# A change to a kernel

A Trainium2 kernel in raw Bass. Each change is traced through the code before it is run; then its result is given, and at the end why.

## The inputs

From the reference program:

~~~python
D_MODEL = 1024
BATCH = 1
SEQ = 256
DEPTH = 2
DEC_BATCH = 8
DEC_SEQ = 4
PAST_LEN = 1024
PAGE_SIZE = 128
N_EVEN = (DEPTH + 1) // 2
N_ODD = DEPTH // 2
HD_A = 64
D_A = D_MODEL // 2
H_A = D_A // HD_A
MOBA_BLOCK = 256
MOBA_TOPK = 3
Q_CHUNK = 16
N_BUCKETS = 32
MAX_DISTANCE = 128
C_CONV = D_MODEL // 2
CONV_W = 31
D_IN_EVEN = 3 * D_A + 2 * C_CONV
D_MIX_EVEN = D_A + C_CONV
D_GM = D_MODEL
GM_CHUNK = 128
G_C = 8
CG = D_GM // G_C
N_MEM = 256
H_X = 4
HD_X = D_MODEL // H_X
N_EXPERTS = 16
N_GROUPS = 4
EPG = N_EXPERTS // N_GROUPS
TOP_K = 2
D_FF = 512
ALPHA = (2 * DEPTH) ** 0.25
BETA = (8 * DEPTH) ** -0.25
LN_EPS = 1e-5
kernel_name = 'hybrid_moba_conv_gmlp_moe_decoder_step'
~~~

The reference program's inputs, by name, type and shape:

~~~text
x_prompt: float32 [1, 256, 1024]
x_sample: float32 [8, 4, 1024]
cache_k: float32 [1, 80, 128, 8, 64]
cache_v: float32 [1, 80, 128, 8, 64]
state_conv: float32 [1, 8, 30, 512]
cache_mem_k: float32 [2, 8, 256, 4, 256]
cache_mem_v: float32 [2, 8, 256, 4, 256]
page_table: int32 [8, 8]
mem_prompt: float32 [1, 256, 1024]
rel_bias: float32 [32, 8]
w_in_even: float32 [1, 1024, 2560]
conv_w: float32 [1, 31, 512]
conv_b: float32 [1, 512]
conv_ln_g: float32 [1, 512]
conv_ln_b: float32 [1, 512]
w_out_even: float32 [1, 1024, 1024]
w_in_odd: float32 [1, 1024, 2048]
sgu_ln_g: float32 [1, 1024]
sgu_ln_b: float32 [1, 1024]
sgu_w: float32 [1, 8, 128, 128]
sgu_b: float32 [1, 8, 128]
w_out_odd: float32 [1, 1024, 1024]
w_xq: float32 [2, 1024, 1024]
w_xkv: float32 [2, 1024, 2048]
w_xo: float32 [2, 1024, 1024]
w_router: float32 [1024, 16]
router_bias: float32 [16]
w_exp_gate: float32 [2, 16, 1024, 512]
w_exp_up: float32 [2, 16, 1024, 512]
w_exp_down: float32 [2, 16, 512, 1024]
ln_g: float32 [2, 3, 1024]
ln_b: float32 [2, 3, 1024]
~~~

## The kernel

This version passes the check below. Parts that the changes do not touch are left out, as marked.

~~~python
from contextlib import ExitStack
import numpy as np
import concourse.bass as bass
from concourse import mybir
ALU = mybir.AluOpType
ACT = mybir.ActivationFunctionType
X = mybir.AxisListType.X
F32 = mybir.dt.float32
I32 = mybir.dt.int32
BF16 = mybir.dt.bfloat16
P = 128
D = 1024
SEQ = 256
DB, DS = 8, 4
NTOK = SEQ + DB * DS
S0 = SEQ
DEPTH = 2
PAST, PAGE = 1024, 128
NPAGE = PAST // PAGE
# ... lines 20 to 22 left out
NB_BUCKET, MAXDIST = 32, 128
NMEM, HX, HDX = 256, 4, 256
NE, NG, EPG, DFF = 16, 4, 4, 512
FT = D // P
ALPHA = (2 * DEPTH) ** 0.25
# ... lines 28 to 30 left out
SLOTS = 6
KSTEPS, XSTEPS = 16, 8
PROMPT_SCORES_AFTER, PROMPT_VALUES_AFTER, MEMORY_VALUES_AFTER = 1, 10, 5
# ... lines 34 to 45 stand in the diff
def bucket(n):
    n = np.maximum(n, 0)
    half = NB_BUCKET // 2
    nf = np.maximum(n, 1).astype(np.float32)
# ... lines 50 to 52 left out
def shape_constants():
    c = np.zeros((P, NCONST), np.float32)
    c[:, C_ID:C_ID + P] = np.eye(P)
    row = np.arange(P)
# ... lines 57 to 67 left out
    c[:, C_ONCE:C_ONCE + 48] = 1
    c[32:, C_ONCE + 32:C_ONCE + 48] = 0
    c[:, C_LIMIT:C_LIMIT + NFURTHER] = CAP * np.arange(1, NFURTHER + 1) + 0.5
    c[:, C_PLACE:C_PLACE + NE] = CAP * np.arange(NE)
# ... lines 72 to 77 stand in the diff
        t[32 * j + bucket(n)[n >= 0], T_OH4 + np.arange(380)[n >= 0]] = 1
        k = np.arange(PAST)
# ... lines 80 to 84 left out
def unit_order():
# ... lines 86 to 89 left out
    for l in range(DEPTH):
# ... lines 91 to 96 left out
        u += [("memK", l, g, h) for g in range(2) for h in range(2)]
        u += [("memV", l, g, t) for g in range(2) for t in range(2)]
# ... lines 99 to 105 stand in the diff
def tile_order():
    t = []
    def add(stage, n, owners):
        t.extend((stage, i, owners[i % len(owners)]) for i in range(n))
# ... lines 110 to 150 left out
    for l in range(DEPTH):
# ... lines 152 to 190 left out
        if l + 1 < DEPTH:
            t.append((f"mk{l + 1}", 0, "s"))
        add(f"router{l}", 1, "s")
        add(f"xtok{l}", 6, "s")
# ... lines 195 to 201 stand in the diff
    return t
PTPO = [("pt", 0), ("pt", 1), ("pt", 2), ("pt", 3), ("po", 0), ("pt", 4), ("pt", 5), ("po", 1),
        ("pt", 6), ("pt", 7), ("po", 2), ("po", 3)]
XPTPO = [("xpt", 0), ("xpt", 1), ("xpo", 0), ("xpt", 2), ("xpo", 1), ("xpt", 3), ("xpo", 2), ("xpo", 3)]
def build(nc, x_prompt, x_sample, cache_k, cache_v, state_conv, cache_mem_k, cache_mem_v, page_table,
# ... lines 207 to 212 left out
    UIDX = {u: i for i, u in enumerate(units)}
# ... lines 214 to 218 left out
    for o in OWNER:
        FILLED.append(FILLED[-1] + (o != "-"))
        for k in "vs":
            CUM[k].append(CUM[k][-1] + (o == k))
    with ExitStack() as ctx:
        def sb(name, shape, dt=F32):
            return ctx.enter_context(nc.sbuf_tensor(name, shape, dt))
# ... lines 226 to 235 stand in the diff
        parT = sb("parT", [P, FT, 14])
        cparT = sb("cparT", [P, 4, 34])
        wrt = sb("wrt", [P, FT, NE])
        rbias = sb("rbias", [P, NE])
# ... lines 240 to 244 left out
        psS = ctx.enter_context(nc.psum_tensor("psS", [P, 2, 512], F32))
        psN = ctx.enter_context(nc.psum_tensor("psN", [P, 512], F32))
        psV = ctx.enter_context(nc.psum_tensor("psV", [P, 512], F32))
        def view(off, *shape):
            n = int(np.prod(shape))
            v = arena[:, off:off + n]
            if len(shape) == 2:
                return v.rearrange("p (a b) -> p a b", b=shape[1])
# ... lines 253 to 260 stand in the diff
        prow = view(1536, 1024)
        crow = view(2560, 512)
# ... lines 263 to 267 left out
        xtok = view(7168, 3, 1024)
# ... lines 269 to 294 left out
        PX = view(8192, 8, 256)
        XPT = view(10240, 2, 512)
# ... lines 297 to 306 stand in the diff
        PICK = view(11664, 3, NE)
        MORE = view(11712, NE)
        BASE = view(11728, NE)
        SCAN = view(11744, NE)
        ROW = view(11760, 2, 3)
        WT = view(11766, 2, 3)
        IDX = arena[:, 11772:11778].bitcast(I32).rearrange("p (a b) -> p a b", b=3)
# ... lines 314 to 316 left out
        STEPI, LASTI = arena[:, 11812:11844].bitcast(I32), arena[:, 11844:11845].bitcast(I32)
        STATS = view(11848, 3, 2, 6)
        MV = view(11884, 3, 2)
        VE, SD, RS, NM = (view(11890 + 3 * i, 3) for i in range(4))
        ones = view(11904, P)
# ... lines 322 to 332 stand in the diff
        vT = view(0, 8, NTOK)
# ... lines 334 to 338 left out
        rows_of = [P, P, DB * DS]
        def dram(name, *shape):
            return nc.dram_tensor(name, shape, F32, kind="Internal").ap()
        by_slot = dram("by_slot", NROW, D)
        unit_in = [sem(f"unit_in{i}") for i in range(SLOTS)]
        values_used = sem("values_used")
        acc_full = sem("acc_full")
# ... lines 346 to 383 left out
        mem_in = [sem(f"mem_in{l}") for l in range(DEPTH)]
        qx_ready = sem("qx_ready")
# ... lines 386 to 401 stand in the diff
        norm_ready = sem("token_norm_ready")
# ... lines 403 to 406 left out
        y_left = sem("y_left")
# ... lines 408 to 413 stand in the diff
                self.h = sem(f"{tag}_h")
                self.turned = sem(f"{tag}_h_turned")
                self.ht = sem(f"{tag}_ht")
                self.down = sem(f"{tag}_down")
# ... lines 418 to 425 stand in the diff
        out_even = sem("out_even")
        out_mem = sem("out_mem")
# ... lines 428 to 431 left out
        def slot_rows(c):
            return bass.ds(nc.s_assert_within(CAP * c, 0, NROW - CAP,
                                              skip_runtime_bounds_check_because="there are at most NCHUNK chunks"), CAP)
        def ACC(stage, i):
            return acc[:, TIDX[stage, i] % NACC, :]
        def full(eng, stage, i):
            eng.wait_ge(acc_full, FILLED[TIDX[stage, i] + 1])
# ... lines 439 to 441 left out
        def bank_free(pe, stage, i):
            n = TIDX[stage, i] - NACC
            while n >= 0 and OWNER[n] == "-":
                n -= NACC
            if n >= 0:
                pe.wait_ge(*emptied_by(n))
        def evacuated(eng, stage, i):
            eng.wait_ge(*emptied_by(TIDX[stage, i]))
        def two_banks(stage, i):
            b = TIDX[stage, i] % NACC
            return acc[:, b - 1:b + 1, :]
        def owned(who, stage, n):
# ... lines 454 to 466 stand in the diff
            return 8 * turn_of(nth)
        READER = {("in_even", 0): ("q", 3), ("in_even", 1): ("k", 3), ("in_even", 2): ("v", 2),
# ... lines 469 to 484 left out
        def slot_free(sp, u):
            if u < SLOTS:
# ... lines 487 to 493 stand in the diff
                full(sp, *READER[k])
        block = ctx.enter_context(nc.Block())
        @block.sync
        def _(sp):
            sp.dma_start(xtok[:, 0:2, :], x_prompt[0].rearrange("(t p) d -> p t d", p=P)).then_inc(in_x, 16)
            sp.dma_start(xtok[0:32, 2, :], x_sample.rearrange("b s d -> (b s) d")).then_inc(in_x, 16)
            sp.dma_start(pages[:, :], page_table.rearrange("(a b) n -> a (b n)", a=1)).then_inc(in_pages, 16)
            def mat(w, n):
                return w[:, 512 * n:512 * n + 512].rearrange("(k p) n -> p k n", p=P)
            def load(u, dst8):
                kind = units[u]
                s = unit_in[u % SLOTS]
                if kind[0] in "KV":
                    cache = cache_k if kind[0] == "K" else cache_v
                    _, g, c = kind
                    for b4 in range(4):
                        for t in range(2):
                            at = (4 * g + b4) * NPAGE + 2 * c + t
                            page = sp.value_load(pages[0:1, at:at + 1], min_val=0, max_val=NPHYS - 1)
                            sp.dma_start(dst8[:, 2 * b4 + t, :],
                                         cache[0, bass.ds(page, 1)].rearrange("a t h d -> (a t) (h d)")).then_inc(s, 16)
                    return
                if kind[0] == "memK":
                    _, l, g, h = kind
                    d4 = slot(u).rearrange("p (b t n) -> p b t n", b=4, t=2)
                    for b4 in range(4):
                        rows = cache_mem_k[l, 4 * g + b4].rearrange("(t p) h d -> p t (h d)", p=P)
                        sp.dma_start(d4[:, b4], rows[:, :, 512 * h:512 * h + 512]).then_inc(s, 16)
                    return
                if kind[0] == "memV":
                    _, l, g, t = kind
                    d4 = slot(u).rearrange("p (b n) -> p b n", b=4)
                    for b4 in range(4):
                        rows = cache_mem_v[l, 4 * g + b4].rearrange("(t p) h d -> p t (h d)", p=P)
                        sp.dma_start(d4[:, b4], rows[:, t, :]).then_inc(s, 16)
# ... lines 529 to 533 left out
                else:
                    _, l, n = kind
                    src = mat({"out": (w_out_even, w_out_odd)[l][0], "xkv": w_xkv[l], "xq": w_xq[l],
                               "xo": w_xo[l]}[kind[0]], n)
                sp.dma_start(dst8, src).then_inc(s, 16)
            u = 0
            while u < len(units):
                if units[u] == ("K", 0, 0):
                    sp.wait_ge(in_pages, 16)
                if u == UIDX["V", 0, 0] + SLOTS:
                    sp.wait_ge(kt_read, KSTEPS)
                    sp.dma_start(memtok[0], mem_prompt[0].rearrange("(t p) d -> p t d", p=P)).then_inc(mem_in[0], 16)
                if units[u][0] != "moe":
                    slot_free(sp, u)
                    load(u, slot(u).rearrange("p (k n) -> p k n", k=8))
# ... lines 549 to 578 stand in the diff
                return pe.matmul(out, lhsT, rhs, start=first, stop=last)
            def project(stage, u, rhs, j0, ready=None, cols=NTOK, order=tuple(range(8))):
                W = slot(u).rearrange("p (k n) -> p k n", k=8)
                arrived(pe, u)
                for j in range(4):
# ... lines 584 to 589 left out
                    last.then_inc(acc_full, 1)
            def mean_tile(stage, zz, w1, n, ready):
# ... lines 592 to 595 left out
                last.then_inc(acc_full, 1)
            pe.wait_ge(in_const, 16)
            pe.wait_ge(in_x, 32)
            for i in range(8):
# ... lines 600 to 603 left out
                last.then_inc(acc_full, 1)
# ... lines 605 to 609 left out
            W = slot(2).rearrange("p (k n) -> p k n", k=8)
# ... lines 611 to 658 left out
            def turn_keys(i):
# ... lines 660 to 663 left out
                for b4 in range(4):
                    bank_free(pe, "kt", 4 * i + b4)
                    for f in range(2):
                        for t in range(2):
                            at = P * (2 * fp + f)
# ... lines 669 to 806 left out
            def cross(l):
# ... lines 808 to 825 left out
                def turn_keys(i):
# ... lines 827 to 830 left out
                    for b4 in range(4):
                        bank_free(pe, f"xkt{l}", 4 * i + b4)
                        for f in range(2):
                            for t in range(2):
                                at = P * (2 * fp + f)
# ... lines 836 to 870 left out
                def prompt_values():
                    pe.wait_ge(probs, 3 + (DEPTH + 1) * l + 1)
                    for s, i in XPTPO:
# ... lines 874 to 888 left out
                        last.then_inc(acc_full, 1)
# ... lines 890 to 905 left out
                for i in range(4):
# ... lines 907 to 912 left out
                    last.then_inc(acc_full, 1)
                if l + 1 < DEPTH:
                    memory_turned(l + 1)
# ... lines 916 to 941 stand in the diff
                bank_free(pe, f"router{l}", 0)
                for t, r in enumerate(rows_of):
# ... lines 944 to 948 left out
                last.then_inc(acc_full, 1)
                for i in range(6):
                    t, half = i // 2, i % 2
# ... lines 952 to 955 left out
                    last.then_inc(acc_full, 1)
# ... lines 957 to 960 left out
                for t in (3, 0, 1, 2):
                    for s_ in range(min(t + 1, 3)):
                        last = mm(R[:, NE * t:NE * t + NE], cst[:, C_BEFORE:C_BEFORE + P] if s_ == t else ones,
                                  MASK[:, s_, :], s_ == 0, s_ == min(t, 2))
# ... lines 965 to 1020 stand in the diff
                        bank_free(pe, f"xf{l}", f)
                        for t, r in enumerate(rows_of):
# ... lines 1023 to 1025 left out
                        last.then_inc(acc_full, 1)
            for l in range(DEPTH):
                if l:
# ... lines 1029 to 1033 left out
                    mean_tile("vvar", mixT, ones_d[:, :], 8, lambda k: pe.wait_ge(sq_v, k // 2 + 1))
                    pe.wait_ge(w_masked, 1)
                    for i in range(2):
# ... lines 1037 to 1039 left out
                        last.then_inc(acc_full, 1)
# ... lines 1041 to 1045 left out
                    last.then_inc(acc_full, 1)
                    for i in range(6):
                        t, half = i // 2, i % 2
                        n = P if t < 2 else 32
                        bank_free(pe, "vtok", i)
                        for f in range(4):
                            if i < 2:
                                pe.wait_ge(vn_ready, 4 * half + f + 1)
                            last = pe.transpose(ACC("vtok", i)[0:n, P * f:P * f + P],
                                                vT[:, 4 * half + f, P * t:P * t + n], ident)
                        last.then_inc(acc_full, 1)
# ... lines 1057 to 1080 left out
        def evac(eng, who, stage, n, body):
            for i in owned(who, stage, n):
                full(eng, stage, i)
                body(i, ACC(stage, i)).then_inc(emptied[who], 1)
# ... lines 1085 to 1092 left out
        def common(eng, who):
            copy, scale = copier(eng, who), scaler(eng, who)
            def rows(i):
                return P if i < 2 else 32
            def xkt(l, i):
                for n in (4 * i + 1, 4 * i + 3):
# ... lines 1099 to 1101 left out
                    if l == 0 and i == 0:
                        eng.wait_ge(slots_zero, 16 * NXT)
                    if 8 * l + i >= 2:
                        eng.wait_ge(xk_read, 8 * l + max(i - 1, 0))
                    copy(MKT[l][i % 2][:, n % 4 - 1:n % 4 + 1, :], two_banks(f"xkt{l}", n)).then_inc(emptied[who], 1)
            def kt(i, between=lambda n: None):
                for n in (4 * i + 1, 4 * i + 3):
# ... lines 1109 to 1111 left out
                    copy(KT[:, i % 2, n % 4 - 1:n % 4 + 1, :], two_banks("kt", n)).then_inc(emptied[who], 1)
# ... lines 1113 to 1115 left out
            return dict(
# ... lines 1117 to 1130 left out
                mk=lambda l: evac(eng, who, f"mk{l}", 4, lambda i, a: copy(
# ... lines 1132 to 1135 left out
                mktok=lambda l: cnew_left(l) or evac(eng, who, f"mktok{l}", 4, lambda i, a: copy(
                    mktok[l][:, i // 2, 512 * (i % 2):512 * (i % 2) + 512], a)),
                xq=lambda l: evac(eng, who, f"xq{l}", 8, lambda i, a: scale(qT[:, i, :], a[:, 0:NTOK], HDX ** -0.5)),
# ... lines 1139 to 1147 stand in the diff
        def sample_rows(eng, who, g):
            copy = copier(eng, who)
            full(eng, f"pvt{g}", 0)
# ... lines 1151 to 1157 left out
            ins.then_inc(emptied[who], 1)
        def ptpo(eng, who, table, l=None):
            copy = copier(eng, who)
            for s, i in table:
# ... lines 1162 to 1178 left out
                ins.then_inc(emptied[who], 1)
        @block.vector
        def _(dve):
            steps = [0]
            def link(ins):
                steps[0] += 1
                ins.then_inc(dve_step, 1)
                dve.wait_ge(dve_step, steps[0])
# ... lines 1187 to 1338 left out
            for l in range(DEPTH):
# ... lines 1340 to 1391 left out
                dve.tensor_tensor(PX, PX, st[:, 48:56].unsqueeze(2).to_broadcast([P, 8, 256]), ALU.mult).then_inc(probs, 1)
# ... lines 1393 to 1401 left out
                def mem_rows(g):
                    dve.wait_ge(values_used, 8 + 4 * l + 2 * g + 2)
                    dve.tensor_copy(XPV[:, 1, :], psN[:, :]).then_inc(xpv_ready, 1)
# ... lines 1405 to 1424 left out
                if l + 1 < DEPTH:
                    cm["memT"](l + 1)
# ... lines 1427 to 1432 stand in the diff
                sc, sel, cmp_ = RT[:, 48:96], RT[:, 96:144], RT[:, 144:336]
# ... lines 1434 to 1473 left out
                dve.tensor_tensor(POS, R[:, 0:48].rearrange("p (t e) -> p t e", t=3),
                                  BASE.unsqueeze(1).to_broadcast([P, 3, NE]), ALU.add).then_inc(emptied["v"], 1)
                evacuated(dve, f"rank{l}", 0)
                link(dve.tensor_tensor(POS, POS, MASK, ALU.mult))
# ... lines 1478 to 1492 stand in the diff
                link(dve.reciprocal(mx, mx))
                link(dve.tensor_tensor(COMB, tmp.rearrange("p (t e) -> p t e", t=3),
                                       mx.unsqueeze(2).to_broadcast([P, 3, NE]), ALU.mult))
                for pick in range(2):
# ... lines 1497 to 1528 stand in the diff
                    dve.wait_ge(gathered[t], 32 * (l + 1))
                    link(dve.scalar_tensor_tensor(out=YA[0:r, t, :], in0=YA[0:r, t, :], scalar=WT[0:r, 0, t:t + 1],
                                                  in1=XTOK[0:r, t, :], op0=ALU.mult, op1=ALU.add))
# ... lines 1532 to 1563 left out
        def _(act):
# ... lines 1565 to 1635 left out
            for f in range(4):
                act.wait_ge(scl_c, f + 1)
                act.activation(mixT[:, 4 + f, :], mixT[:, 4 + f, :], ACT.Silu, bias=cparT[:, f, 33:34],
                               scale=cparT[:, f, 32:33]).then_inc(cv_ready, 1)
# ... lines 1640 to 1652 left out
            def norm_rows(l, t):
                r = rows_of[t]
                act.wait_ge(norm_ready, 3 * l + t + 1)
                act.activation(YA[0:r, t, :], YA[0:r, t, :], ACT.Identity, bias=NM[0:r, t:t + 1],
                               scale=RS[0:r, t:t + 1]).then_inc(normed, 1)
            for l in range(DEPTH):
# ... lines 1659 to 1697 left out
                def mem_rows(g):
                    act.wait_ge(values_used, 8 + 4 * l + 2 * g + 2)
                    act.activation(XPV[:, 0, :], psV[:, :], ACT.Copy).then_inc(xpv_ready, 1)
# ... lines 1701 to 1717 left out
                    .then_inc(emptied["s"], 1)
# ... lines 1719 to 1742 stand in the diff
                    act.wait_ge(var_ready, 3 * l + t + 1)
                    act.activation(SD[0:r, t:t + 1], VE[0:r, t:t + 1], ACT.Sqrt).then_inc(sd_ready, 1)
                    if l + 1 < DEPTH and t == 0:
# ... lines 1746 to 1751 left out
                if l + 1 < DEPTH:
                    evac(act, "s", f"xf{l}", 8, lambda f, a: act.activation(
                        xT[:, f, :], a[:, 0:NTOK], ACT.Identity, bias=parT[:, f, 3 * l + 8:3 * l + 9],
                        scale=parT[:, f, 3 * l + 2:3 * l + 3]))
        @block.gpsimd
        def _(pool):
# ... lines 1758 to 1767 left out
            pool.dma_start(rbias[:, :], router_bias.rearrange("(a e) -> a e", a=1).to_broadcast([P, NE])).then_inc(in_misc, 16)
            pool.dma_start(tab, table).then_inc(in_table, 16)
# ... lines 1770 to 1806 left out
            for l in range(DEPTH):
# ... lines 1808 to 1810 left out
                if l == 0:
# ... lines 1812 to 1815 left out
                    for n in range(NXT):
                        r = min(P, NROW - P * n)
                        pool.dma_start(by_slot[P * n:P * n + r], NOUGHT[0:r]).then_inc(slots_zero, 16)
                    full(pool, "xpo0", 3)
                    pool.dma_start(memtok[1], mem_prompt[0].rearrange("(t p) d -> p t d", p=P)).then_inc(mem_in[1], 16)
                for i in range(4):
# ... lines 1822 to 1848 stand in the diff
                    for pick, to in ((0, YA), (1, YB)):
                        pool.indirect_dma_start(to[0:r, t, :], None, by_slot,
                                                bass.IndirectOffsetOnAxis(IDX[0:r, pick, t:t + 1], 0)).then_inc(gathered[t], 16)
                if l == 0:
# ... lines 1853 to 1860 left out
                    pool.tensor_copy(W4R, W4.unsqueeze(2).to_broadcast([DS, 8, DB, DS])).then_inc(w_masked, 1)
# ... lines 1862 to 1876 left out
            pool.wait_ge(out_mem, 32 * DEPTH)
# ... lines 1878 to 1884 left out
def kernel(**inputs):
# ... lines 1886 to 1892 left out
    for name in _INS + list(consts):
        a = _np.ascontiguousarray(inputs[name] if name in inputs else consts[name])
        arrays[f"in_{name}"] = a
        args.append(nc.dram_tensor(f"in_{name}", a.shape, _mybir.dt.from_np(a.dtype), kind="ExternalInput").ap())
    for i, shape in enumerate(_OUTS):
        args.append(nc.dram_tensor(f"out_{i}", shape, _mybir.dt.float32, kind="ExternalOutput").ap())
# ... lines 1899 to 1901 left out
~~~

## The check

Each version is built for the chip and then run in the instruction-level simulator with its race detector on. The run must end, and the outputs must be finite and agree with the reference within bounds. A version can fail by a data race, a semaphore race, a deadlock, NaN or inf, wrong values, a read of memory that it has not written, or a refusal by the build. The simulator fills memory that was never written with NaN and refuses most reads of bytes that still belong to an earlier tile. The race detector takes semaphore waits and drains, with what follows from them, as order. Queue order serves between TensorE's matmuls and transposes, except in the row-tile case below; on another engine it does not order a compute instruction's write after an earlier compute instruction's read, whatever the distance. It also counts as data races, when nothing orders them, two engines on one PSUM bank and 32-partition quadrant, reads included; two matmuls from different row tiles of one tiling mode into one bank and quadrant; and two Pool instructions in which different Q7 cores both read or both write the same 16 partitions, the cores being counted from each operand's start partition. A wait on an engine's compute instruction covers its earlier compute instructions. Most reads of SBUF or PSUM bytes last written under another tensor's name are refused, padding included.

## Change 1, to the kernel above

~~~diff
--- before.py
+++ after.py
@@ -34,12 +34,13 @@
 UNIT = 8 * 512
 NACC = 4
 C_ID, C_OWN, C_IDX, C_FIRST, C_TRI = 0, 128, 192, 196, 200
-C_BEFORE, C_ONCE, C_LIMIT, C_PLACE, C_BLOCK, C_REP = 216, 344, 392, 400, 416, 448
-NCONST = 480
+C_BEFORE, C_ONCE, C_LIMIT, C_PLACE, C_BLOCK, C_REP, C_ROW = 216, 344, 392, 400, 416, 448, 480
+NCONST = 512
 CAP = 32
 NCHUNK = NE + (2 * NTOK - NE) // CAP
 NROW = CAP * NCHUNK
 NXT = -(-NROW // P)
+SETS = 3
 NFURTHER = -(-NTOK // CAP) - 1
 T_OH4, T_OHS = 0, 380
 NTABLE = 380 + PAST + DB * DS
@@ -72,6 +73,7 @@
     r = np.arange(32)
     c[:32, C_BLOCK:C_BLOCK + 32] = (r[:, None] // 4 == r[None, :] // 4) & (r[:, None] <= r[None, :])
     c[:4, C_REP:C_REP + 32] = np.tile(np.eye(4), 8)
+    c[:, C_ROW:C_ROW + CAP] = np.arange(CAP)
     t = np.zeros((P, NTABLE), np.float32)
     for j in range(4):
         n = np.arange(380) - 252 + 128 - j
@@ -99,7 +101,7 @@
         u += [("xo", l, n) for n in range(2)]
         if l + 1 < DEPTH:
             u += [("xkv", l + 1, n) for n in range(2)]
-        u += [("moe", l, n) for n in range(3 * NE)]
+        u += [("moe", l, n) for n in range(SLOTS)]
         if l + 1 < DEPTH:
             u += [("xkv", l + 1, n) for n in range(2, 4)]
     return u
@@ -195,7 +197,6 @@
         add(f"rank{l}", 1, "v")
         if l + 1 < DEPTH:
             t += [(f"mk{l + 1}", n, "s") for n in (1, 2, 3)]
-        add(f"xg{l}", 2 * NXT, "vs")
         if l + 1 < DEPTH:
             add(f"mv{l + 1}", 4, "s")
             add(f"xf{l}", 8, "vs")
@@ -226,10 +227,8 @@
         def sem(name):
             return ctx.enter_context(nc.semaphore(name))
         ring = sb("ring", [P, SLOTS, UNIT])
-        xT = sb("xT", [P, FT, NTOK])
-        zT = sb("zT", [P, FT, NTOK])
-        mixT = sb("mixT", [P, FT, NTOK])
-        qT = sb("qT", [P, FT, NTOK])
+        feats = sb("feats", [P, 4 * FT * NTOK])
+        xT, zT, mixT, qT = (feats[:, FT * NTOK * i:FT * NTOK * (i + 1)].rearrange("p (f m) -> p f m", f=FT) for i in range(4))
         arena = sb("arena", [P, 17408])
         cst = sb("cst", [P, NCONST])
         ones_d = sb("ones_d", [P, P])
@@ -253,8 +252,6 @@
             if len(shape) == 3:
                 return v.rearrange("p (a b c) -> p a b c", b=shape[1], c=shape[2])
             return v
-        def flat(t, a, b):
-            return t.rearrange("p f m -> p (f m)")[:, 0:a * b].rearrange("p (a b) -> p a b", b=b)
         ident = cst[:, C_ID:C_ID + P]
         KT = view(0, 8, 512).rearrange("p (s b) m -> p s b m", s=2)
         tab = view(0, NTABLE)
@@ -297,10 +294,9 @@
         QX = [arena[:, a:a + 2048].rearrange("p (b f m) -> p b f m", f=8, m=32) for a in (11264, 4096)]
         MKT = [[view(13312, 4, 512), view(15360, 4, 512)], [view(2048, 4, 512), view(15104, 4, 512)]]
         memtok = [view(2048, 2, 1024), view(8448, 2, 1024)]
-        XE = view(0, FT, NROW)
+        EXTRA = [arena[:, 0:UNIT], arena[:, UNIT:2 * UNIT], feats[:, 2 * FT * NTOK:2 * FT * NTOK + UNIT]]
         YA, YB = view(0, 3, 1024), view(3072, 3, 1024)
         XTOK = view(8448, 3, 1024)
-        XROWS = [flat(b, 2, 1024) for b in (zT, mixT, qT)]
         POS = view(11520, 3, NE)
         COMB = view(11568, 3, NE)
         MASK = view(11616, 3, NE)
@@ -322,11 +318,14 @@
         OVER = view(12032, NE, NFURTHER)
         RT = arena[:, 12128:12128 + 672]
         work = zT.rearrange("p f m -> p (f m)")
-        XS = work[:, 0:256].rearrange("p (f m) -> p f m", m=CAP)
-        SG = work[:, 256:512]
-        H = work[:, 512:768]
-        HT = work[:, 768:896].rearrange("p (j m) -> p j m", j=2)
-        YS = work[0:CAP, 896:1920]
+        XS = work[:, 0:256].rearrange("p (j m) -> p j m", j=2)
+        XR = work[:, 256:512]
+        SG = work[:, 512:768]
+        H = work[:, 768:1024]
+        HT = work[:, 1024:1152].rearrange("p (j m) -> p j m", j=2)
+        YS = work[:, 1152:1664]
+        PT, EQA, EQB = (work[:, 1664 + 96 * i:1760 + 96 * i].rearrange("p (t m) -> p t m", m=CAP) for i in range(3))
+        LEFT = work[:, 1952:1958].rearrange("p (a b) -> p a b", b=3)
         W4 = arena[0:DS, 10496:10528].rearrange("p (g t) -> p g t", g=8)
         W4R = arena[0:DS, 10528:10784].rearrange("p (g b t) -> p g b t", g=8, b=DB)
         GAMMA, BETA = view(12800, 1024), view(13824, 1024)
@@ -386,16 +385,13 @@
         comb_ready = sem("comb_ready")
         ranks_ready = sem("ranks_ready")
         scores_set = sem("router_scores_set")
-        slots_ready = sem("slots_ready")
-        scattered = sem("scattered")
         nought = sem("nought_set")
         slots_zero = sem("slots_zero")
-        rows_in = [sem(f"rows_in{i}") for i in range(3)]
+        extra_in = [sem(f"extra_in{i}") for i in range(3)]
         ones_ready = sem("rank_ones_ready")
         steps_ready = sem("steps_ready")
         x_scaled = sem("x_scaled")
-        gate_up_used = sem("gate_up_used")
-        down_used = sem("down_used")
+        expert_used = sem("expert_used")
         gathered = [sem(f"gathered{t}") for t in range(3)]
         var_ready = sem("token_var_ready")
         sd_ready = sem("token_sd_ready")
@@ -408,6 +404,11 @@
         y_right = sem("y_right")
         class Chunks:
             def __init__(self, tag):
+                self.table = sem(f"{tag}_table")
+                self.compared = sem(f"{tag}_compared")
+                self.picked = sem(f"{tag}_picked")
+                self.rows_out = sem(f"{tag}_rows_out")
+                self.rows_turned = sem(f"{tag}_rows_turned")
                 self.rows = sem(f"{tag}_x_rows")
                 self.gate_up = sem(f"{tag}_gate_up")
                 self.silu = sem(f"{tag}_silu")
@@ -418,8 +419,6 @@
                 self.y = sem(f"{tag}_y")
                 self.stored = sem(f"{tag}_y_stored")
         chunks = [Chunks(f"chunk{l}") for l in range(DEPTH)]
-        def matrix_done(sp, j, n):
-            sp.wait_ge((gate_up_used, gate_up_used, down_used)[j], n)
         g_in = sem("gmlp_in")
         w_masked = sem("w_masked")
         mixed = sem("mixed")
@@ -454,13 +453,19 @@
             return [i for i in range(n) if OWNER[TIDX[stage, i]] == who]
         def slot(u):
             return ring[:, u % SLOTS, :]
-        LANDED = []
+        def experts_in(j):
+            return -(-(NE - j // 3) // SETS)
+        LANDED, BEFORE = [], []
         total = [0] * SLOTS
         for n, k in enumerate(units):
-            total[n % SLOTS] += 16 * (8 if k[0] in "KV" else 4 if k[0][:3] == "mem" else 1)
+            BEFORE.append(total[n % SLOTS])
+            total[n % SLOTS] += 16 * (8 if k[0] in "KV" else 4 if k[0][:3] == "mem" else experts_in(k[2]) if k[0] == "moe" else 1)
             LANDED.append(total[n % SLOTS])
-        def arrived(eng, u, more=0):
-            eng.wait_ge(unit_in[u % SLOTS], LANDED[u] + more)
+        def arrived(eng, u):
+            eng.wait_ge(unit_in[u % SLOTS], LANDED[u])
+        def place(l, p, j):
+            u = UIDX["moe", l, 3 * p + j] if p < 2 else None
+            return (slot(u), unit_in[u % SLOTS], BEFORE[u]) if p < 2 else (EXTRA[j], extra_in[j], 16 * experts_in(6) * l)
         def turn_of(nth):
             return 2 * (nth // 3) + nth % 3
         def xr(nth):
@@ -487,7 +492,8 @@
                 return
             k = units[u - SLOTS]
             if k[0] == "moe":
-                matrix_done(sp, k[2] % 3, NE * k[1] + k[2] // 3 + 1)
+                p = k[2] // 3
+                sp.wait_ge(expert_used, NE * k[1] + p + 1 + SETS * (experts_in(3 * p) - 1))
             elif k[0] in ("V", "memV"):
                 sp.wait_ge(values_used, 4 * k[1] + k[2] + 1 if k[0] == "V" else 8 + 4 * k[1] + 2 * k[2] + k[3] + 1)
             else:
@@ -549,30 +555,26 @@
                     u += 1
                     continue
                 l = units[u][1]
-                def expert_pair(i, first):
-                    for j in range(6):
-                        if first:
-                            slot_free(sp, u + j)
-                        else:
-                            matrix_done(sp, j % 3, NE * l + j // 3 - 1 + 2 * i)
-                        e = 2 * i + j // 3
-                        w = (w_exp_gate, w_exp_up, w_exp_down)[j % 3]
-                        k = 8 if j % 3 < 2 else 4
-                        sp.dma_start(slot(u + j).rearrange("p (k n) -> p k n", k=k),
-                                     w[l, bass.ds(e, 1)].rearrange("a (k p) n -> p (a k) n", p=P))\
-                          .then_inc(unit_in[(u + j) % SLOTS], 16)
-                expert_pair(0, True)
-                sp.wait_ge(scattered, 16 * 6 * (l + 1))
-                for n in range(3):
-                    sp.dma_start(XROWS[n], by_slot[256 * n:256 * n + 256].rearrange("(t p) d -> p t d", p=P))\
-                      .then_inc(rows_in[n], 16)
-                full(sp, f"xg{l}", 3)
-                sp.dma_start(XROWS[0], by_slot[768:1024].rearrange("(t p) d -> p t d", p=P)).then_inc(rows_in[0], 16)
-                full(sp, f"xg{l}", 5)
-                sp.dma_start(XROWS[1][0:NROW - 1024, 0, :], by_slot[1024:NROW]).then_inc(rows_in[1], 16)
-                with sp.Fori(1, NE // 2) as i:
-                    expert_pair(i, False)
-                u += 3 * NE
+                def expert(e, p, n):
+                    for j in range(3):
+                        where, landed, _ = place(l, p, j)
+                        w = (w_exp_gate, w_exp_up, w_exp_down)[j]
+                        sp.dma_start(where.rearrange("p (k n) -> p k n", k=(8, 8, 4)[j]),
+                                     w[l, bass.ds(e, 1)].rearrange("a (k p) n -> p (a k) n", p=P)).then_inc(landed, 16)
+                for p in range(2):
+                    for j in range(3):
+                        slot_free(sp, u + 3 * p + j)
+                    expert(p, p, 0)
+                full(sp, f"var{3 * l + 1}", 0)
+                sp.wait_ge(out_mem, 32 * (l + 1))
+                expert(2, 2, 0)
+                with sp.Fori(1, NE // SETS) as n:
+                    for p in range(SETS):
+                        sp.wait_ge(expert_used, NE * l + 1 + p + SETS * (n - 1))
+                        expert(SETS * n + p, p, n)
+                sp.wait_ge(expert_used, NE * l + NE - SETS)
+                expert(NE - 1, 0, NE // SETS)
+                u += SLOTS
         @block.tensor
         def _(pe):
             def mm(out, lhsT, rhs, first, last):
@@ -916,26 +918,37 @@
                 mean_tile(f"var{nth}", mixT, ones_d[:, :], 8, lambda k: pe.wait_ge(squared, 4 * turn_of(nth) + k // 2 + 1))
                 if l + 1 < DEPTH:
                     memory_keys(l + 1, (0,))
+            def pick(S, c):
+                pe.wait_ge(S.table, c + 1)
+                for t in range(3):
+                    for q in range(4):
+                        last = mm(psN[32 * q:32 * q + 32, 0:256], PT[:, t, :], XTOK[:, t, 256 * q:256 * q + 256], t == 0, t == 2)
+                last.then_inc(S.picked, 1)
+            def turn_picked(S, c):
+                pe.wait_ge(S.rows_out, c + 1)
+                for j in range(2):
+                    last = pe.transpose(psN[:, P * j:P * j + P], XR[:, P * j:P * j + P], ident)
+                last.then_inc(S.rows_turned, 1)
             def gate_and_up(S, c, Wg, Wu):
                 pe.wait_ge(S.rows, c + 1)
                 for k in range(8):
                     for q in range(4):
-                        last = mm(psS[32 * q:32 * q + 32, 0, 0:256], XS[:, k, :],
+                        last = mm(psS[32 * q:32 * q + 32, 0, 0:256], XS[:, k % 2, 32 * (k // 2):32 * (k // 2) + 32],
                                   (Wg, Wu)[q // 2][:, k, 256 * (q % 2):256 * (q % 2) + 256], k == 0, k == 7)
                 last.then_inc(S.gate_up, 1)
             def turn_h(S, c):
                 pe.wait_ge(S.h, c + 1)
+                pe.wait_ge(S.y, c + 1)
                 for j in range(2):
-                    last = pe.transpose(psN[:, P * j:P * j + P], H[:, P * j:P * j + P], ident)
+                    last = pe.transpose(psV[:, P * j:P * j + P], H[:, P * j:P * j + P], ident)
                 last.then_inc(S.turned, 1)
             def down(S, c, Wd):
-                pe.wait_ge(S.y, c + 1)
                 pe.wait_ge(S.ht, c + 1)
                 for k in range(4):
                     for q in range(4):
                         last = mm(psV[32 * q:32 * q + 32, 0:256], HT[:, k % 2, 32 * (k // 2):32 * (k // 2) + 32],
                                   Wd[:, k, 256 * q:256 * q + 256], k == 0, k == 3)
-                return last.then_inc(S.down, 1)
+                last.then_inc(S.down, 1)
             def mark(signal):
                 mm(acc[0:32, 3, 511:512], ident[:, 0:32], ident[:, 0:1], True, True).then_inc(signal, 1)
             def experts(l):
@@ -965,56 +978,35 @@
                 last.then_inc(acc_full, 1)
                 if l + 1 < DEPTH:
                     memory_keys(l + 1, (1, 2, 3))
-                for i in range(2 * NXT):
-                    t, half = i // 2, i % 2
-                    r = min(P, NROW - P * t)
-                    if half == 0 and t % 2 == 0:
-                        pe.wait_ge(rows_in[t // 2 % 3], 16 * (1 + t // 6 + (2 * l if t // 2 % 3 < 2 else l)))
-                    bank_free(pe, f"xg{l}", i)
-                    for f in range(4):
-                        at = 512 * half + P * f
-                        last = pe.transpose(ACC(f"xg{l}", i)[:, P * f:P * f + r], XROWS[t // 2 % 3][0:r, t % 2, at:at + P],
-                                            ident[0:r, 0:r])
-                    last.then_inc(acc_full, 1)
-                for i in range(2 * NXT):
-                    evacuated(pe, f"xg{l}", i)
+                S = chunks[l]
+                pick(S, 0)
+                turn_picked(S, 0)
+                def expert(e, p, n):
+                    W = []
+                    for j in range(3):
+                        where, landed, before = place(l, p, j)
+                        W.append(where.rearrange("p (k n) -> p k n", k=(8, 8, 4)[j]))
+                        pe.wait_ge(landed, before + 16 + 16 * n)
+                    extra = pe.value_load(STEPI[0:1, bass.ds(2 * e, 1)], min_val=0, max_val=NFURTHER)
+                    first = pe.value_load(STEPI[0:1, bass.ds(2 * e + 1, 1)], min_val=0, max_val=NCHUNK - 1)
+                    with pe.Fori(0, extra + 1) as j:
+                        c = first + j
+                        gate_and_up(S, c, W[0], W[1])
+                        pick(S, c + 1)
+                        turn_h(S, c)
+                        turn_picked(S, c + 1)
+                        down(S, c, W[2])
+                    mark(expert_used)
                 pe.wait_ge(steps_ready, l + 1)
-                S = chunks[l]
-                u0 = UIDX["moe", l, 0]
-                def matrices(e):
-                    return [slot(u0 + 3 * (e % 2) + j).rearrange("p (k n) -> p k n", k=(8, 8, 4)[j]) for j in range(3)]
-                def expert_in(e, j, pairs_on):
-                    arrived(pe, u0 + 3 * (e % 2) + j, 16 * pairs_on)
-                def expert(e, n, i, into):
-                    Wg, Wu, Wd = matrices(e)
-                    extra = pe.value_load(STEPI[0:1, bass.ds(2 * n, 1)], min_val=0, max_val=NFURTHER)
-                    first = pe.value_load(STEPI[0:1, bass.ds(2 * n + 1, 1)], min_val=0, max_val=NCHUNK - 1)
-                    expert_in(e, 2, i)
-                    with pe.If(extra > 0):
-                        with pe.Fori(0, extra) as j:
-                            c = first + j
-                            gate_and_up(S, c + 1, Wg, Wu)
-                            down(S, c, Wd)
-                            turn_h(S, c + 1)
-                    c = first + extra
-                    mark(gate_up_used)
-                    if into is not None:
-                        Ng, Nu, _ = matrices(e + 1)
-                        expert_in(e + 1, 0, into), expert_in(e + 1, 1, into)
-                        gate_and_up(S, c + 1, Ng, Nu)
-                    down(S, c, Wd)
-                    mark(down_used)
-                    if into is not None:
-                        turn_h(S, c + 1)
-                Wg, Wu, _ = matrices(0)
-                expert_in(0, 0, 0), expert_in(0, 1, 0)
-                gate_and_up(S, 0, Wg, Wu)
-                turn_h(S, 0)
-                with pe.Fori(0, NE // 2 - 1) as i:
-                    expert(0, 2 * i, i, i)
-                    expert(1, 2 * i + 1, i, i + 1)
-                expert(0, NE - 2, NE // 2 - 1, NE // 2 - 1)
-                expert(1, NE - 1, NE // 2 - 1, None)
+                for i in range(3 if l + 1 < DEPTH else 0):
+                    evacuated(pe, f"mk{l + 1}", i + 1)
+                for i in range(6):
+                    evacuated(pe, f"xtok{l}", i)
+                evacuated(pe, f"rank{l}", 0)
+                with pe.Fori(0, NE // SETS) as n:
+                    for p in range(SETS):
+                        expert(SETS * n + p, p, n)
+                expert(NE - 1, 0, NE // SETS)
                 if l + 1 < DEPTH:
                     memory_values(l + 1)
                     for f in range(8):
@@ -1139,9 +1131,6 @@
                 xkt=xkt,
                 xtok=lambda l: evac(eng, who, f"xtok{l}", 6, lambda i, a: copy(
                     XTOK[0:rows_of[i // 2], i // 2, 512 * (i % 2):512 * (i % 2) + 512], a[0:rows_of[i // 2], :])),
-                xg=lambda l: evac(eng, who, f"xg{l}", 2 * NXT, lambda i, a: copy(
-                    XE[:, 4 * (i % 2):4 * (i % 2) + 4, P * (i // 2):min(P * (i // 2) + P, NROW)],
-                    a.rearrange("p (f m) -> p f m", f=4)[:, :, 0:min(P, NROW - P * (i // 2))])),
                 vtok=lambda: evac(eng, who, "vtok", 6, lambda i, a: copy(
                     gvtok[0:rows(i // 2), i // 2, 512 * (i % 2):512 * (i % 2) + 512], a[0:rows(i // 2), :])),
             )
@@ -1427,6 +1416,8 @@
                 normalise(3 * l + 1)
                 dve.memset(RT[:, 48:96], 1.0).then_inc(scores_set, 1)
                 dve.memset(ones, 1.0).then_inc(ones_ready, 1)
+                dve.memset(XTOK[32:64, 2, :], 0.0)
+                dve.memset(XTOK[64:128, 2, :], 0.0)
                 dve.memset(MV, 0.0).then_inc(chunks[l].y, 1)
                 evacuated(dve, f"router{l}", 0)
                 dve.wait_ge(in_misc, 16)
@@ -1478,15 +1469,27 @@
                 dve.tensor_reduce(ROW[:, 0, :], POS, X, ALU.max)
                 link(dve.tensor_reduce(ROW[:, 1, :], POS, X, ALU.add))
                 link(dve.tensor_tensor(ROW[:, 1, :], ROW[:, 1, :], ROW[:, 0, :], ALU.subtract))
-                dve.tensor_copy(IDX, ROW).then_inc(slots_ready, 1)
+                S = chunks[l]
+                row = cst[:, C_ROW:C_ROW + CAP].unsqueeze(1).to_broadcast([P, 3, CAP])
+                def table(c):
+                    dve.wait_ge(S.table, c)
+                    compare(c)
+                def compare(c):
+                    dve.tensor_tensor(EQA, LEFT[:, 0, :].unsqueeze(2).to_broadcast([P, 3, CAP]), row, ALU.is_equal)
+                    dve.tensor_tensor(EQB, LEFT[:, 1, :].unsqueeze(2).to_broadcast([P, 3, CAP]), row, ALU.is_equal)                       .then_inc(S.compared, 1)
+                    dve.wait_ge(S.compared, c + 1)
+                    dve.tensor_tensor(PT, EQA, EQB, ALU.add)
+                    dve.tensor_scalar(LEFT, LEFT, -float(CAP), None, ALU.add).then_inc(S.table, 1)
+                link(dve.tensor_copy(LEFT, ROW))
+                compare(0)
                 link(dve.tensor_copy(STEPS.rearrange("p (e j) -> p e j", j=2)[:, :, 0], MORE))
                 link(dve.tensor_scalar(STEPS.rearrange("p (e j) -> p e j", j=2)[:, :, 1], BASE, 1.0 / CAP, None, ALU.mult))
                 link(dve.tensor_tensor(LASTF, MORE[:, NE - 1:NE], STEPS[:, 2 * NE - 1:2 * NE], ALU.add))
+                dve.tensor_copy(IDX, ROW)
                 dve.tensor_copy(STEPI, STEPS)
                 dve.tensor_copy(LASTI, LASTF).then_inc(steps_ready, 1)
-                dve.wait_ge(out_mem, 32 * (l + 1))
-                cm["xg"](l)
-                full(dve, f"xg{l}", 2 * NXT - 1)
+                dve.wait_ge(S.picked, 1)
+                table(1)
                 dve.memset(H[0:64, :], 0.0)
                 link(dve.tensor_tensor(tmp, sc, top, ALU.mult))
                 link(dve.tensor_reduce(mx, tmp.rearrange("p (t e) -> p t e", t=3), X, ALU.add))
@@ -1497,32 +1500,24 @@
                     link(dve.tensor_tensor(PICK, POS, ROW[:, pick, :].unsqueeze(2).to_broadcast([P, 3, NE]), ALU.is_equal))
                     link(dve.tensor_tensor(PICK, PICK, COMB, ALU.mult))
                     link(dve.tensor_reduce(WT[:, pick, :], PICK, X, ALU.add))
-                S = chunks[l]
-                def hidden(c):
+                def chunk(c):
                     dve.wait_ge(S.silu, c + 1)
                     dve.tensor_tensor(H[64:128, :], SG[64:128, :], psS[64:128, 0, 0:256], ALU.mult).then_inc(S.h, 1)
-                def hidden_turned(c):
                     dve.wait_ge(S.turned, c + 1)
-                    dve.tensor_copy(HT, psN[:, 0:256].rearrange("p (j m) -> p j m", j=2)[:, :, 64:128]).then_inc(S.ht, 1)
-                def rows_out(c):
+                    dve.tensor_copy(HT, psV[:, 0:256].rearrange("p (j m) -> p j m", j=2)[:, :, 64:128]).then_inc(S.ht, 1)
+                    table(c + 2)
+                def rows_left(c, to):
                     dve.wait_ge(S.down, c + 1)
-                    for q in range(4):
-                        last = dve.tensor_copy(YS[:, 256 * q:256 * q + 256], psV[32 * q:32 * q + 32, 0:256])
-                    last.then_inc(S.y, 1)
+                    dve.tensor_copy(to, psV[:, 0:256]).then_inc(S.y, 1)
                 dve.wait_ge(steps_ready, l + 1)
                 last = dve.value_load(LASTI[0:1, 0:1], min_val=NE - 1, max_val=NCHUNK - 1)
-                hidden(0)
-                hidden_turned(0)
-                hidden(1)
-                rows_out(0)
-                hidden_turned(1)
-                with dve.Fori(1, last) as c:
-                    hidden(c + 1)
-                    dve.wait_ge(S.stored, 16 * c)
-                    rows_out(c)
-                    hidden_turned(c + 1)
-                dve.wait_ge(S.stored, 16 * last)
-                rows_out(last)
+                for c in range(2):
+                    chunk(c)
+                    rows_left(c, YS[:, 256 * c:256 * c + 256])
+                with dve.Fori(2, last + 1) as c:
+                    chunk(c)
+                    dve.wait_ge(S.stored, 64 * (c - 1))
+                    rows_left(c, YS[:, bass.ds((c & 1) * 256, 256)])
                 dve.wait_ge(x_scaled, l + 1)
                 def z_rows(t):
                     r = rows_of[t]
@@ -1719,24 +1714,21 @@
                 cm["xtok"](l)
                 if l + 1 < DEPTH:
                     memory_keys(l + 1, (1, 2, 3))
-                act.wait_ge(out_mem, 32 * (l + 1))
-                cm["xg"](l)
                 S = chunks[l]
-                def take(c, at):
-                    act.activation(XS, XE[:, :, at], ACT.Copy).then_inc(S.rows, 1)
-                def silu(c):
+                def rows_in_order(c):
+                    act.wait_ge(S.picked, c + 1)
+                    act.activation(XR, psN[:, 0:256], ACT.Copy).then_inc(S.rows_out, 1)
+                    act.wait_ge(S.rows_turned, c + 1)
+                    act.activation(XS, psN[:, 0:256].rearrange("p (j m) -> p j m", j=2), ACT.Copy).then_inc(S.rows, 1)
+                rows_in_order(0)
+                act.wait_ge(steps_ready, l + 1)
+                last = act.value_load(LASTI[0:1, 0:1], min_val=NE - 1, max_val=NCHUNK - 1)
+                with act.Fori(0, last + 1) as c:
                     act.wait_ge(S.gate_up, c + 1)
                     act.activation(SG[64:128, :], psS[0:64, 0, 0:256], ACT.Silu).then_inc(S.silu, 1)
-                for i in range(2 * NXT):
-                    evacuated(act, f"xg{l}", i)
-                act.wait_ge(steps_ready, l + 1)
-                last = act.value_load(LASTI[0:1, 0:1], min_val=NE - 1, max_val=NCHUNK - 1)
-                take(0, slice(0, CAP))
-                silu(0)
-                with act.Fori(0, last) as c:
-                    take(c + 1, slot_rows(c + 1))
-                    act.wait_ge(S.h, c + 1)
-                    silu(c + 1)
+                    rows_in_order(c + 1)
+                act.activation(XTOK[:, 0:2, :], XTOK[:, 0:2, :], ACT.Copy, scale=ALPHA)
+                act.activation(XTOK[0:32, 2, :], XTOK[0:32, 2, :], ACT.Copy, scale=ALPHA).then_inc(x_scaled, 1)
                 if l + 1 < DEPTH:
                     memory_values(l + 1, (0, 1))
                 for t, r in enumerate(rows_of):
@@ -1822,27 +1814,23 @@
                     evacuated(pool, f"mv{l}", i), evacuated(pool, f"mktok{l}", i)
                 pool.dma_start(new_mem_v[l, 0].rearrange("(t p) h d -> p t (h d)", p=P), mvtok[l]).then_inc(out_mem, 16)
                 pool.dma_start(new_mem_k[l, 0].rearrange("(t p) h d -> p t (h d)", p=P), mktok[l]).then_inc(out_mem, 16)
-                for i in range(6):
-                    evacuated(pool, f"xtok{l}", i)
-                pool.wait_ge(slots_zero, 16 * NXT)
-                pool.wait_ge(slots_ready, l + 1)
-                for t, r in enumerate(rows_of):
-                    for pick in range(2):
-                        pool.indirect_dma_start(by_slot, bass.IndirectOffsetOnAxis(IDX[0:r, pick, t:t + 1], 0),
-                                                XTOK[0:r, t, :], None).then_inc(scattered, 16)
                 if l + 1 == DEPTH:
                     pool.dma_start(GAMMA, ln_g[l, 2:3].to_broadcast([P, D])).then_inc(ln_rows, 16)
                     pool.dma_start(BETA, ln_b[l, 2:3].to_broadcast([P, D])).then_inc(ln_rows, 16)
-                pool.wait_ge(scattered, 16 * 6 * (l + 1))
-                pool.tensor_scalar(XTOK[:, 0:2, :], XTOK[:, 0:2, :], ALPHA, None, ALU.mult)
-                pool.tensor_scalar(XTOK[0:32, 2, :], XTOK[0:32, 2, :], ALPHA, None, ALU.mult).then_inc(x_scaled, 1)
                 S = chunks[l]
+                pool.wait_ge(slots_zero, 16 * NXT)
                 pool.wait_ge(steps_ready, l + 1)
                 last = pool.value_load(LASTI[0:1, 0:1], min_val=NE - 1, max_val=NCHUNK - 1)
-                with pool.Fori(0, last + 1) as c:
+                def store(rows, at):
+                    for q in range(4):
+                        pool.dma_start(by_slot[rows, 256 * q:256 * q + 256], YS[32 * q:32 * q + 32, at]).then_inc(S.stored, 16)
+                pool.wait_ge(S.y, 2)
+                store(slice(0, CAP), slice(0, 256))
+                with pool.Fori(1, last + 1) as c:
                     pool.wait_ge(S.y, c + 2)
-                    pool.dma_start(by_slot[slot_rows(c)], YS).then_inc(S.stored, 16)
-                pool.wait_ge(S.stored, 16 * last + 16)
+                    pool.wait_ge(S.stored, 64 * c)
+                    store(slot_rows(c), bass.ds((c & 1) * 256, 256))
+                pool.wait_ge(S.stored, 64 * last + 64)
                 pool.tensor_tensor(SPARE, LASTF[0:1], LASTF[0:1], ALU.add).then_inc(all_stored, 1)
                 pool.wait_ge(all_stored, l + 1)
                 for t, r in enumerate(rows_of):
~~~

### Trace

1. Diff, in order.
   - Constants: `C_ROW`, `NCONST` 512, `SETS = 3`. Moe units per layer drop from 48 to 6. The `xg` tiles go.
   - Buffers: `feats` merges four tensors. `EXTRA` is three matrix places. `XE` and `XROWS` go. In zT: `XS`, `XR`, `SG`, `H`, `HT`, `YS`, `PT`, `EQA`, `EQB`, `LEFT`.
   - Semaphores: `expert_used`, `extra_in` and five new ones per `Chunks`.
   - SP: three expert sets. PE: `pick`/`turn_picked` in psN, `turn_h` in psV, new waits before the loop.
   - DVE: memsets of XTOK, `compare`/`table`, two halves of YS. ACT: `rows_in_order`, scaling of XTOK.
   - Pool: scatter and its waits removed, four stores per chunk.

2. Expert sets. `experts_in`: j=0..2 gives ceil(16/3)=6, j=3..5 gives 5, j=6 gives 5. SP loads experts 0, 1, 2, then n=1..4 loads 3..14, then 15 in set 0. Wait at n=1, p=0: `expert_used` 16l+1, expert 0 done. At n=4, p=2: 1+2+9=12, expert 11 done. Last: 13, expert 12 done. PE waits `before + 16 + 16n`: set 0 at n=5 waits 96, set 2 at n=4 waits 80. `BEFORE` for EXTRA is 80l. `slot_free` afterwards waits 16 for set 0 and 14 for set 1. Counts agree.

3. Layout of picked rows. XR[32q+m, b] is feature 256q+b. The transpose j puts it at XS[b', j, 32q+m], feature 256q+128j+b'. `gate_and_up` reads k%2, 32*(k//2): feature 128k. H and HT follow the same pattern and `down` uses row block k. Values agree.

4. Padding rows. If t=2 rows 32..127 have ROW 0, they give PT 2 in slot 0, but XTOK there is zero from the memsets on [32:64] and [64:128], so the product is 0. LEFT falls by 32 per chunk, and small integers are exact in fp32.

5. Is PT overwritten while PE reads it? `table(c + 2)` in `chunk(c)` follows `S.turned, c + 1`. PE issues `pick(S, c + 1)` before `turn_h(S, c)`, so the wait covers the read. `table(1)` waits `S.picked, 1`. EQA and LEFT are fenced by `S.table` and `S.compared`. Closed.

6. psN and psV. ACT reads psN twice. `pick(c+1)` comes after `S.rows, c + 1`, so after the second read. The transposes wait `rows_out`. psV: `turn_h(c)` waits `S.y, c + 1`, with MV's memset giving the first 1; `down` waits `S.ht`. The next `gate_and_up` waits for rows sent after silu, and `S.h` was waited in `turn_h`. No bank shared without order here.

7. YS halves. DVE at c=2 waits stored 64: chunk 0 left. Pool at c=1 waits 64, at c=last waits 64·last. Chunk c−1 is issued only after 64(c−1), so later increments cannot meet the wait falsely. The Trainium skill's DMA page warns about DMAs in flight sharing one semaphore; these four are awaited at their full total.

8. Deadlock. DVE `compare(0)` → PE `pick(0)` → ACT `rows_out` → PE transposes → ACT `rows`. DVE reaches `table(1)` after sending `steps_ready`. At c=last PE needs table last+2; DVE gave last+1 before `chunk(last)`. No cycle.

9. Who orders ACT's writes of XTOK before `pick(S, 0)`? Writer: `cm["xtok"](l)`, six tiles owned by "s". Before the change the reader was Pool's scatter, behind `evacuated(pool, f"xtok{l}", i)` for all six; that block is removed. Now PE reads `XTOK[:, t, 256 * q:256 * q + 256]` for t=0..2. Its own wait is only `S.table, c + 1`, sent by DVE. The new `evacuated(pe, f"xtok{l}", i)` lines stand after `pick(S, 0)` and `turn_picked(S, 0)`.

10. Does bank rotation close it? Tiles in order: xtok0..5 at n..n+5, rank at n+6, and mk1..3 at n+7..n+9 only if l+1 < DEPTH. Layer 0: rank needs n+2 empty, and mk1, mk2, mk3 need n+3, n+4, n+5. `memory_keys(l + 1, (1, 2, 3))` precedes the pick, so all six evacuations are awaited. Layer 1: no mk tiles. Rank's bank wait reaches only as far as xtok2. Tiles 3, 4, 5 (t=1 second half, and both halves of t=2 rows 0..31) stay unordered with the pick.

11. Does DVE's `S.table` carry ACT's progress in layer 1? In the printed DVE lines, `evacuated(dve, f"router{l}", 0)` concerns a tile ACT empties before xtok. Then `evacuated(dve, f"rank{l}", 0)` is DVE's own. The `link` lines are DVE only. `turn_picked` waits for ACT, but after the matmuls of `pick` were issued. Lines 1434 to 1473 and 957 to 960 are left out; no printed line closes it. ACT's copy probably finishes first in time, but the detector asks for a semaphore.

12. Pool's removed block had a second duty. In layer 1 the DMAs into `GAMMA` and `BETA` (arena 12800..14847) stood behind the xtok evacuations and `slots_ready`. Now only the mv and mktok evacuations precede them in print. The users of these columns in layer 1 are left out; a second possible race, left open.

13. EXTRA. Arena 0..8191 lies inside the former XE (0..8447), and SP waits `out_mem` first. Place 3 covers mixT and part of qT behind `full(sp, f"var{3 * l + 1}", 0)`, when PE has read the squares. Whether normalisation reuses mixT later is left out. YA and YB are gathered after the last store, hence after PE's last down.

14. XTOK scaling by ACT follows `rows_in_order(last+1)`, whose `picked` covers all PE reads. Closed.

15. Build. cst grows by 128 bytes and feats equals the four former tensors. Operands start on quadrants. Nothing to refuse in print.

16. Weighing. Counts, layout and the chunk pipeline hold. What remains is the layer 1 read of XTOK by `pick(S, 0)` against ACT's last three xtok copies, with the GAMMA/BETA timing behind it. Since the detector goes by semaphores, the forecast is a data race, with a fair chance that an unseen wait closes it.

Verdict before the run: it fails with a data race (chance of passing: 30 in 100).

### Result

The version failed with a data race.

~~~text
RaceCondition: Single-core race (core 0)
READ(arena) without proper synchronization with prior op WRITE(arena) which is Activation instruction #388, but this READ is only synchronized with Activation instructions through #387.
Prior Instruction I-8963 : ACT Activation wait:S[acc_full]>=391 out=[dt.float32@arena_set+9984:[[17408, 128], [1, 512]]] in=[dt.float32@acc_set:[[2048, 128], [1, 512]], 0, 1, 0] func=ActivationFunctionType.Copy  update:S[emptied_by_act]++1
Current Instruction I-6247 :  PE Matmult out=[dt.float32@psN_set+32768:[[512, 32], [1, 256]]] in=[dt.float32@arena_set+9984:[[17408, 128], [1, 256]], dt.float32@feats_set+4000:[[9216, 128], [1, 32]]] start_tensor_calc=False stop_tensor_calc=False tile_size=(128, 32) tile_position=(0, 64) 
~~~

## Trying a fix

Steps 9 to 11 found it: arena 9984 is `XTOK[:, 1, 512:]`, written by the fourth `xtok1` copy, ACT #388; `pick(S, 0)` is ordered only through #387. The PE waits must precede it. The order that step 12 misses before `GAMMA` and `BETA` is restored too.

~~~diff
--- before.py
+++ after.py
@@ -980,4 +980,6 @@
                     memory_keys(l + 1, (1, 2, 3))
                 S = chunks[l]
+                for i in range(6):
+                    evacuated(pe, f"xtok{l}", i)
                 pick(S, 0)
                 turn_picked(S, 0)
@@ -1001,6 +1003,4 @@
                 for i in range(3 if l + 1 < DEPTH else 0):
                     evacuated(pe, f"mk{l + 1}", i + 1)
-                for i in range(6):
-                    evacuated(pe, f"xtok{l}", i)
                 evacuated(pe, f"rank{l}", 0)
                 with pe.Fori(0, NE // SETS) as n:
@@ -1815,10 +1815,12 @@
                 pool.dma_start(new_mem_v[l, 0].rearrange("(t p) h d -> p t (h d)", p=P), mvtok[l]).then_inc(out_mem, 16)
                 pool.dma_start(new_mem_k[l, 0].rearrange("(t p) h d -> p t (h d)", p=P), mktok[l]).then_inc(out_mem, 16)
+                S = chunks[l]
+                for i in range(6):
+                    evacuated(pool, f"xtok{l}", i)
+                pool.wait_ge(slots_zero, 16 * NXT)
+                pool.wait_ge(steps_ready, l + 1)
                 if l + 1 == DEPTH:
                     pool.dma_start(GAMMA, ln_g[l, 2:3].to_broadcast([P, D])).then_inc(ln_rows, 16)
                     pool.dma_start(BETA, ln_b[l, 2:3].to_broadcast([P, D])).then_inc(ln_rows, 16)
-                S = chunks[l]
-                pool.wait_ge(slots_zero, 16 * NXT)
-                pool.wait_ge(steps_ready, l + 1)
                 last = pool.value_load(LASTI[0:1, 0:1], min_val=NE - 1, max_val=NCHUNK - 1)
                 def store(rows, at):
~~~

All six ACT copies are now awaited before the first read of `XTOK`, in both layers. ACT copies them before it needs `S.picked`, so no cycle arises. Pool's waits need only work that precedes the chunk loop, and no count changes. A second race could still show: the early loads into `EXTRA`, whose earlier users are partly left out, were ordered by less than the old loads of `XROWS`. Chance of passing: 73 in 100.

The patched version passed the check.

The run confirms that the PE waits close the race on `XTOK`; the patched version was not run on a chip. The picks stay, but in layer 1 `pick(S, 0)` can no longer overlap the last three copies. The Pool hunk guesses at left-out users of the `GAMMA` and `BETA` columns. No run tested it alone, so the order it "restored" is not shown to be needed. DVE sends `steps_ready` after the point where it sent `slots_ready` before the change, so this wait is also stricter than the old one.

## Why change 1 failed

The deciding rule comes from the message: a read needs a synchronised path from the other engine's write. Before the change Pool's scatter supplied it, with six xtok waits ahead of the first read of the token rows. The Trainium skill's overview says engines meet only through semaphores, so a chip could multiply by stale rows.

The trace in hindsight. Steps 9 and 10 decided it: the waits placed after the read, and the reach of the bank waits in layer 1.

Step 8 is false in "DVE gave last+1 before `chunk(last)`". `compare(0)` gives 1, `table(1)` gives 2 and `chunk(c)` raises the count to c+3, so before `chunk(last)` it is last+2, exactly what PE waits for. With last+1 there would be a deadlock.

Steps 11, 12 and 13 leaned on left-out lines. The failing run settles step 11: nothing hidden carried ACT's progress. Step 12 stays open: the failing run had those loads without the waits but reported only the race on `XTOK`, and the patched version adds the waits. Of step 13's doubt about `mixT`, the checker found no race in the patched version, which leaves SP's waits for those loads as they were.

To carry over. When a change removes a consumer that waited for every tile of a buffer and lets another engine read it earlier, check in every layer that its first read is ordered after the last write, by its own waits or by what follows from another engine's, counting how far accidental bank-reuse waits reach.
